# A change to a kernel

A Trainium2 kernel in raw Bass. Each change is traced through the code before it is run; then its result is given, and at the end why.

## The inputs

From the reference program:

~~~python
D_MODEL = 1024
BATCH = 1
SEQ = 1024
DEPTH = 2
DEC_BATCH = 8
DEC_SEQ = 1
PAST_LEN = 2048
PAGE_SIZE = 128
HEAD_DIM = 64
CONV_WIDTH = 256
CONV_K = 3
MLA_HEADS = 8
Q_RANK = 256
KV_RANK = 128
QK_NOPE = 64
QK_ROPE = 32
V_DIM = 64
ROPE_THETA = 10000.0
Q_BLOCK = 128
MLSTM_HEADS = 4
MLSTM_DH = 64
MLSTM_WIDTH = MLSTM_HEADS * MLSTM_DH
MLSTM_CHUNK = 64
MIX_WIDTH = CONV_WIDTH + MLA_HEADS * V_DIM + MLSTM_WIDTH
N_MIX_HEADS = MIX_WIDTH // HEAD_DIM
N_IN = 3 * CONV_WIDTH + Q_RANK + KV_RANK + QK_ROPE + 4 * MLSTM_WIDTH + 2 * MLSTM_HEADS
N_GROUPS = 4
EXPERTS_PER_GROUP = 8
N_EXPERTS = N_GROUPS * EXPERTS_PER_GROUP
TOP_K = 2
D_EXPERT = 256
MOE_BLOCK = 128
D_PLE = 256
DN_ALPHA = (2 * DEPTH) ** 0.25
DN_BETA = (8 * DEPTH) ** -0.25
LN_EPS = 1e-5
RMS_EPS = 1e-6
kernel_name = "hymba_conv_mla_mlstm_hmoe_step"
~~~

The reference program's inputs, by name, type and shape:

~~~text
x_prompt: float32 [1, 1024, 1024]
x_sample: float32 [8, 1, 1024]
cache_ckv: float32 [2, 160, 128, 128]
cache_krope: float32 [2, 160, 128, 32]
state_conv: float32 [2, 8, 2, 256]
state_mlstm_C: float32 [2, 8, 4, 64, 64]
state_mlstm_n: float32 [2, 8, 4, 64]
state_mlstm_m: float32 [2, 8, 4]
page_table: int32 [8, 16]
p_prompt: float32 [2, 1, 1024, 256]
p_sample: float32 [2, 8, 1, 256]
ln0_g: float32 [1024]
ln0_b: float32 [1024]
w_in: float32 [2, 1024, 2216]
conv_w: float32 [2, 3, 256]
q_norm_g: float32 [2, 256]
w_uq: float32 [2, 256, 768]
kv_norm_g: float32 [2, 128]
w_ukv: float32 [2, 128, 1024]
mlstm_gate_b: float32 [2, 8]
mix_norm_g: float32 [2, 1024]
w_out: float32 [2, 1024, 1024]
ln1_g: float32 [2, 1024]
ln1_b: float32 [2, 1024]
w_group: float32 [2, 1024, 4]
b_group: float32 [2, 4]
w_expert: float32 [2, 1024, 32]
b_expert: float32 [2, 32]
e_gate: float32 [2, 32, 1024, 256]
e_up: float32 [2, 32, 1024, 256]
e_down: float32 [2, 32, 256, 1024]
w_pe: float32 [2, 256, 1024]
w_pg: float32 [2, 1024, 1024]
ln2_g: float32 [2, 1024]
ln2_b: float32 [2, 1024]
~~~

## The kernel

This version passes the check below. Parts that the changes do not touch are left out, as marked.

~~~python
from contextlib import ExitStack, nullcontext
import concourse.bass as bass
from concourse import mybir
F32 = mybir.dt.float32
I32 = mybir.dt.int32
ALU = mybir.AluOpType
ACT = mybir.ActivationFunctionType
AX = mybir.AxisListType
ds = bass.ds
P = 128
D = 1024
KC = D // P
SEQ, DECB, PAST = 1024, 8, 2048
DEPTH = 2
TP = SEQ // P
NT = TP + 1
# ... lines 17 to 32 left out
SCALE = float(QK) ** -0.5
PAGES, PAGE = PAST // P, P
# ... lines 35 to 43 left out
class Steps:
    def __init__(self, eng, sem, turn, steps):
        self.eng, self.sem, self.base, self.steps, self.n = eng, sem, turn * steps, steps, 0
    def did(self, ins):
        self.n += 1
        ins.then_inc(self.sem, 1)
    def wait(self):
        self.eng.wait_ge(self.sem, self.base + self.n)
    def end(self):
        assert self.n == self.steps, (self.n, self.steps)
# ... lines 54 to 60 left out
    def sb(self, name, shape, dt=F32):
        return self.ctx.enter_context(self.nc.sbuf_tensor(name, shape, dt))
    def ps(self, name, shape, dt=F32):
        return self.ctx.enter_context(self.nc.psum_tensor(name, shape, dt))
    def sem(self, name):
        s = self.ctx.enter_context(self.nc.semaphore(name))
        self.sems.append(s.num)
        return s
# ... lines 69 to 82 left out
def of_layer(ap, layer):
    inner = "abcd"[:len(ap.shape) - 1]
    return ap[ds(layer, 1)].rearrange(f"l {' '.join(inner)} -> (l {inner[0]}) {' '.join(inner[1:])}")
def row_of_layer(ap, layer):
    return ap[ds(layer, 1), :].broadcast_to([P, ap.shape[1]])
def layer_norm_steps(dve, st, x, stats, mv, rstd_in, hold):
# ... lines 89 to 91 left out
    dve.memset(hold, 0.0)
    st.did(dve.bn_aggr(mv, stats[:, :, :]))
    st.wait()
    st.did(dve.tensor_scalar(rstd_in, mv[:, 1:2], LN_EPS, None, ALU.add))
LX = KVR
class PagedCache:
    COUNTS = (32, 9 * H, 3 * TP)
    assert sum(COUNTS) == DECB * PAGES
    def __init__(self, ph):
        self.table = ph.sb("pc_table", [1, DECB * PAGES], I32)
        self.ckv = ph.sb("pc_ckv", [P, DECB * PAGES, LX])
        self.kr = ph.sb("pc_kr", [P, DECB * PAGES, ROPE])
        self.table_loaded = ph.sem("table_loaded")
        self.pages_loaded = [ph.sem(f"pages_loaded{i}") for i in range(3)]
    def load(self, eng, d, layer, first, count, phase):
        n_phys = d["cache_ckv"].shape[1]
        with eng.Fori(0, count) as p:
            page = eng.value_load(self.table[0:1, ds(first + p, 1)], min_val=0, max_val=n_phys - 1)
            eng.dma_start(self.ckv[:, ds(first + p, 1), 0:KVR].rearrange("k o n -> k (o n)"),
                          d["cache_ckv"][ds(layer, 1), ds(page, 1)].rearrange("l g k n -> (l g k) n")).then_inc(self.pages_loaded[phase], 16)
            eng.dma_start(self.kr[:, ds(first + p, 1), :].rearrange("k o n -> k (o n)"),
                          d["cache_krope"][ds(layer, 1), ds(page, 1)].rearrange("l g k n -> (l g k) n")).then_inc(self.pages_loaded[phase], 16)
# ... lines 114 to 119 stand in the diff
assert ZCOLS * SGROUPS * SBANKS == N_IN and DECB <= SROWS
def stream_and_project(nc, d, layer, ident):
    w_tok, row = d["sb_weight"], d["sb_row"]
    entry = layer is None
    following = 0 if entry else (layer + 1) % DEPTH
    assert NT % R_SLOTS == 0
    with Phase(nc) as ph:
        name = "en" if entry else "co"
        w = ph.sb(f"{name}_w", [P, KC, N_IN])
        xT = ph.sb(f"{name}_xT", [P, 2, KC, P])
        z = ph.sb(f"{name}_z", [P, 2, N_IN])
        g = ph.sb(f"{name}_g", [P, D])
        b = ph.sb(f"{name}_b", [P, D])
        base = ph.sb(f"{name}_base", [P, R_SLOTS, D])
        o = ph.sb(f"{name}_o", [P, R_SLOTS, D])
        stats = ph.sb(f"{name}_stats", [P, 2, 6])
        mv = ph.sb(f"{name}_mv", [P, 2, 2])
# ... lines 137 to 142 stand in the diff
            zero_stored = d["sw"]["zero_stored"]
        else:
            r1 = ph.sb("co_r1", [P, R_SLOTS, D])
            r2 = ph.sb("co_r2", [P, R_SLOTS, D])
            gathered = [d["sw"][f"gathered{i}"] for i in range(R_SLOTS)]
        tp = [ph.ps(f"{name}_tp{i}", [P, 4, P]) for i in range(2)]
        zp = [ph.ps(f"{name}_zp{i}", [P, 512]) for i in range(NZ)]
# ... lines 150 to 157 stand in the diff
        with nc.Block() as block:
            @block.sync
            def _(sp):
                def load(t):
# ... lines 162 to 173 stand in the diff
                    with projecting(sp):
                        if t < TP:
                            sp.wait_ge(z_ready, NZ * (t + 1))
                            sp.dma_start(d["Z"][ds(PAD + t * P, P)], z[:, t % 2, :]).then_inc(z_stored[t % 2], 16)
                        else:
                            sp.wait_ge(z_ready, NZ * TP + SBANKS)
                            for j in range(SGROUPS):
                                cols = slice(j * SBANKS * ZCOLS, (j + 1) * SBANKS * ZCOLS)
                                sp.dma_start(d["Z"][PAD + SEQ:PAD + SEQ + SROWS, cols],
                                             z[j * SROWS:(j + 1) * SROWS, t % 2, 0:SBANKS * ZCOLS]).then_inc(z_stored[t % 2], 16)
                with projecting(sp):
                    sp.wait_ge(z_stored[0], 16 * (NT // 2 + SGROUPS))
                    sp.wait_ge(z_stored[1], 16 * (NT // 2))
                    sp.sem_inc(z_ended, 1)
            @block.gpsimd
            def _(pool):
                if entry:
                    pool.memset(zero[:, :], 0.0).then_inc(zeroed, 1)
                    pool.wait_ge(zeroed, 1)
                    pool.dma_start(d["Z"][0:PAD], zero[0:PAD, :]).then_inc(zero_stored, 16)
                    pool.dma_start(d["XR"][XROWS - P:XROWS], zero[:, 0:D]).then_inc(zero_stored, 16)
                    pool.dma_start(d["YR"][XROWS - P:XROWS], zero[:, 0:D]).then_inc(zero_stored, 16)
                    pool.dma_start(d["Y"][SEQ:ROWS], zero[:, 0:D]).then_inc(zero_stored, 16)
# ... lines 197 to 203 stand in the diff
                    if t == TP:
                        pool.memset(r1[:, s, :], 0.0).then_inc(zeroed, 1)
                        pool.memset(r2[:, s, :], 0.0).then_inc(zeroed, 1)
                        pool.wait_ge(zeroed, 2)
# ... lines 208 to 213 stand in the diff
                    pe.wait_ge(o_ready, t + 1)
                    if t >= 1:
                        pe.wait_ge(xT_ready, 2 * t)
                    for c in range(KC):
                        last = pe.transpose(tp[c // 4][:, c % 4, :], o[:, t % R_SLOTS, c::KC], ident[:, :])
                        if c % 4 == 3:
                            last.then_inc(tp_done, 1)
                def samples_projected(t):
                    pe.wait_ge(xT_ready, 2 * t + 2)
                    for n in range(SBANKS):
                        pe.wait_ge(z_ready, NZ * (t - 1) + n + 1)
                        for c in range(KC):
                            for j in range(SGROUPS):
                                c0 = (j * SBANKS + n) * ZCOLS
                                last = pe.matmul(zp[n][j * SROWS:(j + 1) * SROWS, 0:ZCOLS], xT[:, t % 2, c, 0:SROWS], w[:, c, c0:c0 + ZCOLS],
                                                 start=(c == 0), stop=(c == KC - 1), skip_group_check=True)
                        last.then_inc(z_done, 1)
# ... lines 231 to 238 stand in the diff
                                pe.wait_ge(z_ready, NZ * (t - 1) + n + 1)
                            for c in range(KC):
                                last = pe.matmul(zp[n][:, 0:cn], xT[:, t % 2, c, :], w[:, c, c0:c0 + cn],
                                                 start=(c == 0), stop=(c == KC - 1))
                            last.then_inc(z_done, 1)
                    samples_projected(TP)
            @block.scalar
            def _(act):
                def root(t):
# ... lines 248 to 253 stand in the diff
                        act.dma_start(d["y_all"][rows(t)], o[:, t % R_SLOTS, :]).then_inc(stored[t % R_SLOTS], 16)
                def copy_transposes(t):
                    for n in range(2):
# ... lines 257 to 282 stand in the diff
                            for n in range(SBANKS):
                                act.wait_ge(z_done, NZ * t + n + 1)
                                act.activation(z[:, t % 2, n * ZCOLS:(n + 1) * ZCOLS], zp[n][:, 0:ZCOLS], ACT.Copy).then_inc(z_ready, 1)
                for s in range(R_SLOTS):
                    act.wait_ge(stored[s], 16 * (NT // R_SLOTS))
            @block.vector
            def _(dve):
                def sum_and_variance(t):
                    s, r = t % R_SLOTS, t // R_SLOTS
                    st = Steps(dve, a_steps, t, 4 if entry else 6)
                    dve.wait_ge(loaded[s], 16 * (r + 1))
                    acc = base[:, s, :]
                    if not entry:
                        dve.wait_ge(gathered[s], 32 * (NT // R_SLOTS) * layer + 32 * (r + 1))
                        for k, rk in ((0, r1), (1, r2)):
                            st.did(dve.scalar_tensor_tensor(acc, rk[:, s, :], w_tok[:, k, t:t + 1], acc, ALU.mult, ALU.add))
                            st.wait()
                    layer_norm_steps(dve, st, acc, stats, mv[:, t % 2, :], ve[:, t % 2:t % 2 + 1], hold[:, :])
# ... lines 301 to 328 stand in the diff
        turn(2 * r + 1, 1, r, False, False)
        turn(2 * r + 2, 0, r + 1, False, False)
    turn(NT - 2, 1, (NT - 2) // 2, False, False)
    turn(NT - 1, 0, (NT - 1) // 2, False, True)
def mla_prepare(nc, d, layer, ident, cache):
    with Phase(nc) as ph:
        wuq = ph.sb("mp_wuq", [P, 2, H * QK])
        wukv = ph.sb("mp_wukv", [P, H, NOPE + VD])
        wuk = ph.sb("mp_wuk", [P, H, NOPE])
        wuv = ph.sb("mp_wuv", [P, H, VD])
        gq = ph.sb("mp_gq", [P, QR])
        gkv = ph.sb("mp_gkv", [P, KVR])
        zq = ph.sb("mp_zq", [P, NT, MLA_COLS])
        trig = ph.sb("mp_trig", [P, NT, 2 * HALF])
        sq = ph.sb("mp_sq", [P, QR])
        ss = ph.sb("mp_ss", [P, 2])
        ms = ph.sb("mp_ms", [P, 2])
        sd = ph.sb("mp_sd", [P, 2])
        rs = ph.sb("mp_rs", [P, 2])
        cqn = ph.sb("mp_cqn", [P, QR])
        ckvn = ph.sb("mp_ckvn", [P, 2, KVR])
        kpad = ph.sb("mp_kpad", [P, 2, QK])
        t4 = ph.sb("mp_t4", [P, 4, H, HALF])
# ... lines 352 to 362 left out
        w_loaded, g_loaded, z_loaded, z_first = ph.sem("w_loaded"), ph.sem("g_loaded"), ph.sem("z_loaded"), ph.sem("z_first")
        q_stored, kv_stored, c_stored = ph.sem2("q_stored"), ph.sem2("kv_stored"), ph.sem2("c_stored")
        squares, ms_ready, sd_ready = ph.sem("squares"), ph.sem("ms_ready"), ph.sem("sd_ready")
        w_split, lat_ready, tp_done = ph.sem("w_split"), ph.sem("lat_ready"), ph.sem("tp_done")
# ... lines 367 to 370 left out
        with nc.Block() as block:
            @block.sync
            def _(sp):
                sp.dma_start(zq[:, 0, :], d["Z"][PAD:PAD + P, C_Q:C_Q + MLA_COLS]).then_inc(z_first, 16)
                sp.dma_start(gq[:, :], row_of_layer(d["q_norm_g"], layer)).then_inc(g_loaded, 16)
                sp.dma_start(gkv[:, :], row_of_layer(d["kv_norm_g"], layer)).then_inc(g_loaded, 16)
                sp.dma_start(trig[:, :, :], d["c_trig"].rearrange("(t p) n -> p t n", p=P)).then_inc(g_loaded, 16)
                sp.dma_start(wuq[:, :, :], of_layer(d["w_uq"], layer).rearrange("(k p) n -> p k n", k=2)).then_inc(w_loaded, 16)
                sp.dma_start(wukv[:, :, :].rearrange("p h n -> p (h n)"), of_layer(d["w_ukv"], layer)).then_inc(w_loaded, 16)
# ... lines 380 to 382 left out
                cache.load(sp, d, layer, 0, cache.COUNTS[0], 0)
            def of_tile(buf, t, c0, c1):
                return buf[:, ds(t, 1), c0:c1].rearrange("p t n -> p (t n)")
            @block.scalar
            def _(act):
# ... lines 388 to 401 left out
                def turn(t, s, r, first, last_tile):
# ... lines 403 to 416 left out
                    act.dma_start(of_layer(d["ckv_all"], layer)[rows(t)], ckvn[:, s, :]).then_inc(kv_stored[s], 16)
                    act.dma_start(of_layer(d["krope_all"], layer)[rows(t)], kpad[:, s, NOPE:]).then_inc(c_stored[s], 16)
# ... lines 419 to 424 left out
                act.wait_ge(w_loaded, 32)
# ... lines 426 to 435 left out
            def _(dve):
                NORM_STEPS, ROTATE_STEPS = 10, 7
                def normalise(t, s, r):
                    st = Steps(dve, n_steps, t, NORM_STEPS)
                    dve.wait_ge(squares, 2 * t + 2)
                    st.did(dve.tensor_scalar(ms[:, 0:1], ss[:, 0:1], 1.0 / QR, RMS_EPS, ALU.mult, ALU.add))
                    dve.tensor_scalar(ms[:, 1:2], ss[:, 1:2], 1.0 / KVR, RMS_EPS, ALU.mult, ALU.add).then_inc(ms_ready, 1)
                    dve.wait_ge(sd_ready, t + 1)
                    st.did(dve.reciprocal(rs[:, :], sd[:, :]))
                    st.wait()
                    dve.wait_ge(kv_stored[s], 16 * (3 * r + 1))
                    dve.wait_ge(c_stored[s], 16 * (r + 1))
                    st.did(dve.scalar_tensor_tensor(cqn[:, :], of_tile(zq, t, 0, QR), rs[:, 0:1], gq[:, :], ALU.mult, ALU.mult))
                    st.did(dve.scalar_tensor_tensor(ckvn[:, s, :], of_tile(zq, t, QR, QR + KVR), rs[:, 1:2], gkv[:, :], ALU.mult, ALU.mult))
                    cos, sin = of_tile(trig, t, 0, HALF), of_tile(trig, t, HALF, 2 * HALF)
                    k1, k2 = of_tile(zq, t, QR + KVR, QR + KVR + HALF), of_tile(zq, t, QR + KVR + HALF, MLA_COLS)
                    st.did(dve.tensor_tensor(k4[:, 0, :], k1, cos, ALU.mult))
                    st.did(dve.tensor_tensor(k4[:, 1, :], k2, sin, ALU.mult))
                    st.did(dve.tensor_tensor(k4[:, 2, :], k1, sin, ALU.mult))
                    st.did(dve.tensor_tensor(k4[:, 3, :], k2, cos, ALU.mult))
                    st.wait()
                    st.did(dve.tensor_tensor(kpad[:, s, NOPE:NOPE + HALF], k4[:, 0, :], k4[:, 1, :], ALU.subtract))
                    st.did(dve.tensor_tensor(kpad[:, s, NOPE + HALF:], k4[:, 2, :], k4[:, 3, :], ALU.add))
                    st.wait()
                    dve.sem_inc(lat_ready, 1)
                    st.end()
                def turn(t, s, r, first, last_tile):
                    st = Steps(dve, r_steps, t, ROTATE_STEPS)
# ... lines 464 to 468 left out
                    if not last_tile:
                        normalise(t + 1, 1 - s, r + s)
# ... lines 471 to 482 left out
                    st.did(dve.tensor_tensor(q1, t4[:, 0], t4[:, 1], ALU.subtract))
# ... lines 484 to 486 left out
                    st.end()
# ... lines 488 to 493 left out
                normalise(0, 0, 0)
                skewed_turns(dve, turn)
            @block.tensor
            def _(pe):
# ... lines 498 to 523 left out
                pe.wait_ge(w_loaded, 32)
# ... lines 525 to 527 left out
def attention(nc, d, layer, ident, cache):
# ... lines 529 to 534 left out
    with Phase(nc) as ph:
# ... lines 536 to 551 left out
        p_ready, tp_done, pT_dve, pT_act = ph.sem("p_ready"), ph.sem("tp_done"), ph.sem("pT_dve"), ph.sem("pT_act")
# ... lines 553 to 562 left out
        with nc.Block() as block:
            @block.sync
            def _(sp):
                sp.dma_start(mask[:, :], d["c_causal"]).then_inc(mask_loaded, 16)
                with sp.Fori(0, H // 2) as j:
                    for s in range(2):
# ... lines 569 to 573 left out
                        cache.load(sp, d, layer, cache.COUNTS[0] + 9 * head, 9, 1)
# ... lines 575 to 579 left out
            def _(pe):
# ... lines 581 to 589 left out
                def turn(j, last_turn):
                    for n, (s, qb) in enumerate(units):
                        pe.wait_ge(p_ready, j * n_units + n + 1)
                        for g, blocks in enumerate(groups[n]):
# ... lines 594 to 604 left out
                        for g, blocks in enumerate(groups[n]):
# ... lines 606 to 617 left out
            def _(dve):
# ... lines 619 to 631 left out
                def turn(j, last_turn):
                    st = Steps(dve, steps, j, 3 * n_units)
                    st.base = st.base + 4
                    for n, (s, qb) in enumerate(units):
                        for g, blocks in enumerate(groups[n]):
# ... lines 637 to 651 left out
                first = Steps(dve, steps, 0, 4)
                for n in range(2):
                    maximum(first, 0, n)
                first.end()
                pair_turns(dve, turn)
            @block.scalar
            def _(act):
# ... lines 659 to 661 left out
                def exponentials(j, n):
                    s, qb = units[n % n_units]
                    act.wait_ge(mx_ready, j * n_units + n + 1)
                    act.activation(probs[:, n % 2, 0:(qb + 1) * P], sc[n % 2][:, 0:(qb + 1) * P], ACT.Exp,
                                   bias=nmx[:, n % 2:n % 2 + 1], scale=SCALE, accum_out=total[:, n % 2:n % 2 + 1]).then_inc(p_ready, 1)
                def turn(j, last_turn):
                    for n, (s, qb) in enumerate(units):
                        for g, blocks in enumerate(groups[n]):
# ... lines 670 to 685 left out
            def _(pool):
# ... lines 687 to 700 left out
                with pool.Fori(0, TP) as t:
                    st = Steps(pool, cv, t, 9)
# ... lines 703 to 710 left out
                    st.end()
# ... lines 712 to 714 left out
                pool.dma_start(of_layer(d["conv_p"], layer), u[P - 2:P, 2, :]).then_inc(cv_state, 16)
# ... lines 716 to 720 left out
                pool.dma_start(u[0:DECB, 0:2, :], of_layer(d["state_conv"], layer)).then_inc(cv_in, 16)
                pool.wait_ge(cv_in, IN_ALL * (layer + 1))
                st = Steps(pool, cv, TP, 7)
                st.base = 9 * TP
# ... lines 725 to 728 left out
                pool.dma_start(of_layer(d["conv_s"], layer), u[0:DECB, 1:3, :]).then_inc(cv_state, 16)
# ... lines 730 to 734 left out
def mlstm_prompt(nc, d, layer, ident, cache, sample):
    with Phase(nc) as ph:
# ... lines 737 to 781 left out
        v_steps, x_free, scaled, tp_done = ph.sem("v_steps"), ph.sem("x_free"), ph.sem("scaled"), ph.sem("tp_done")
# ... lines 783 to 793 left out
        with nc.Block() as block:
            @block.sync
            def _(sp):
                sp.dma_start(gz[:, :, :], d["Z"][PAD:PAD + SEQ, C_MI:C_MI + 2 * NH].rearrange("(c p) n -> p c n", p=P)).then_inc(loaded0, 16)
                sp.dma_start(gbias[:, :], row_of_layer(d["mlstm_gate_b"], layer)).then_inc(loaded0, 16)
# ... lines 799 to 802 left out
                sample.load(sp, d, layer)
                with sp.Fori(0, TP // 2) as r:
                    for s in range(2):
# ... lines 806 to 808 left out
                        cache.load(sp, d, layer, cache.COUNTS[0] + cache.COUNTS[1] + 3 * t, 3, 2)
                sp.wait_ge(final, 1)
                sp.dma_start(of_layer(d["C_p"], layer).rearrange("h v e -> v h e"), cT[0:DH, :, :]).then_inc(out_done, 16)
                sp.dma_start(of_layer(d["n_p"], layer).rearrange("(o h) e -> o h e", o=1), cT[DH:VX, :, :]).then_inc(out_done, 16)
                sp.dma_start(of_layer(d["m_p"], layer).rearrange("(h o) -> h o", o=1), m[:, SEQ - 1:SEQ]).then_inc(out_done, 16)
# ... lines 814 to 835 left out
                def transposes(t, s, r):
                    pe.wait_ge(x_loaded[s], 16 * (r + 1))
                    pe.wait_ge(scaled, t + 1)
                    for h in range(NH):
                        last = pe.matmul(pa[:, h, :], headrow[:, h, :], a[:, ds(t * P, P)], start=True, stop=True)
                    last.then_inc(a_done, 1)
                    for h in range(NH):
                        pe.transpose(pg[0][0:DH, h * P:(h + 1) * P], x[:, s, h * DH:(h + 1) * DH], ident[:, :])
                    for h in range(NH):
                        pe.transpose(pg[1][0:DH, h * P:(h + 1) * P], qs[:, s, h, :], ident[:, :])
                    for h in range(NH):
                        last = pe.transpose(pg[2][0:DH, h * P:(h + 1) * P], ks[:, s, h, :], ident[:, :])
                    last.then_inc(tp_done, 1)
# ... lines 849 to 872 left out
            def _(dve):
                g = Steps(dve, g_steps, 0, 29)
# ... lines 875 to 888 left out
                g.did(dve.tensor_tensor(c1, u, c1, ALU.subtract))
# ... lines 890 to 896 left out
                g.did(dve.scalar_tensor_tensor(f, f, 0.0, c1, ALU.min, ALU.subtract))
# ... lines 898 to 909 left out
                g.did(dve.tensor_tensor(a[:, :], b[:, :], m[:, :], ALU.subtract))
                g.did(dve.tensor_tensor(rows4[:, 0, :], gi[:, :], b[:, :], ALU.subtract))
# ... lines 912 to 923 left out
                g.end()
# ... lines 925 to 927 left out
                def scale(v, t, s, r):
                    wi, ws = (cols[:, k, ds(t, 1), :].rearrange("p c h -> p (c h)") for k in (1, 2))
                    xq, xk, xv = (x[:, s, i * MW:(i + 1) * MW].rearrange("p (h n) -> p h n", h=NH) for i in range(3))
                    dve.wait_ge(x_loaded[s], 16 * (r + 1))
                    dve.wait_ge(n_done, t + 1)
                    v.did(dve.tensor_scalar(ks[:, s], xk, DH ** -0.5, None, ALU.mult))
                    v.did(dve.tensor_tensor(qs[:, s], xq, wi.unsqueeze(2).broadcast_to([P, NH, DH]), ALU.mult))
                    v.did(dve.tensor_copy(vx[:, s, :, 0:DH], xv))
                    v.wait()
                    v.did(dve.tensor_tensor(vw[:, s], vx[:, s], ws.unsqueeze(2).broadcast_to([P, NH, VX]), ALU.mult))
                    v.wait()
                    dve.sem_inc(scaled, 1)
# ... lines 940 to 944 left out
                def turn(t, s, r, last_chunk):
                    v = Steps(dve, v_steps, t, TURN)
                    v.base = v.base + AHEAD
                    if not last_chunk:
                        scale(v, t + 1, 1 - s, r + s)
# ... lines 950 to 975 left out
                scale(Steps(dve, v_steps, 0, AHEAD), 0, 0, 0)
                decay_and_keys(0, 0)
                chunks(dve, turn)
                v = Steps(dve, v_steps, TP, 2)
                v.base = 9 * TP
# ... lines 981 to 988 left out
            def _(act):
# ... lines 990 to 1002 left out
                act.activation(rows4[:, 3, :], m[:, :], ACT.Exp, scale=-1.0).then_inc(g_act, 1)
# ... lines 1004 to 1006 left out
                def ahead(t, s):
# ... lines 1008 to 1012 left out
                    for h in range(NH):
                        last = act.activation(dd[:, s, h, :], e[:, s, h, :], ACT.Exp, bias=cols[:, 0, ds(t, 1), h])
# ... lines 1015 to 1028 left out
class StepInputs:
# ... lines 1030 to 1036 left out
    def load(self, eng, d, layer):
        z = d["Z"][PAD + SEQ:PAD + SEQ + DECB]
        for c0, w, src in ((G_Q, DH, z[:, C_MQ:C_MQ + MW].rearrange("b (h n) -> b h n", h=NH)),
                           (G_K, DH, z[:, C_MK:C_MK + MW].rearrange("b (h n) -> b h n", h=NH)),
                           (G_I, 1, z[:, C_MI:C_MI + NH].rearrange("b (h o) -> b h o", o=1)),
                           (G_F, 1, z[:, C_MI + NH:C_MI + 2 * NH].rearrange("b (h o) -> b h o", o=1)),
                           (G_N, DH, of_layer(d["state_mlstm_n"], layer)),
                           (G_M, 1, of_layer(d["state_mlstm_m"], layer).rearrange("b (h o) -> b h o", o=1)),
                           (G_BI, 1, d["mlstm_gate_b"][ds(layer, 1), 0:NH].unsqueeze(2).broadcast_to([DECB, NH, 1])),
                           (G_BF, 1, d["mlstm_gate_b"][ds(layer, 1), NH:].unsqueeze(2).broadcast_to([DECB, NH, 1]))):
            eng.dma_start(self.g[:, c0:c0 + w], src).then_inc(self.loaded, 16)
        eng.dma_start(self.v[:, :], z[:, C_MV:C_MV + MW].rearrange("b (q n) -> b q n", n=VR)).then_inc(self.loaded, 16)
        eng.dma_start(self.o[:, :], z[:, C_MO:C_MO + MW].rearrange("b (q n) -> b q n", n=VR)).then_inc(self.loaded, 16)
        eng.dma_start(self.rep[:, :], d["c_rep"]).then_inc(self.loaded, 16)
        eng.dma_start(self.C[:, :, :].rearrange("p v n -> p (v n)"),
                     of_layer(d["state_mlstm_C"], layer).rearrange("b h (g v) n -> (b h g) (v n)", g=VG)).then_inc(self.loaded, 16)
WGU_B, WD_B = 2 * KC * DE * 4, 2 * D * 4
# ... lines 1054 to 1057 left out
R_WPE = R_WPG + KC * ROW_B
# ... lines 1059 to 1062 left out
R_LOW = R_WR + KC * (4 + 32) * 4
# ... lines 1064 to 1066 left out
R_Y = R_WOUT + KC * ROW_B
# ... lines 1068 to 1075 left out
class OutputInputs:
    def __init__(self, nc, ph):
        place = Place(nc, FIXED_TOP - R_END)
        self.place = place
        self.wout = place.at("op_wout", R_WOUT, [P, KC, D])
# ... lines 1081 to 1083 left out
        self.free_below = place.base + R_WOUT
        self.mixg_loaded, self.wout_loaded, self.y_loaded = ph.sem("mixg_loaded"), ph.sem("wout_loaded"), ph.sem2("y_loaded")
    def load_weights(self, eng, d, layer, buf, src, loaded):
        eng.dma_start(buf[:, :, :].rearrange("p k n -> p (k n)"), of_layer(d[src], layer).rearrange("(p k) n -> p (k n)", k=KC)).then_inc(loaded, 16)
    def load_y(self, eng, d, t):
        eng.dma_start(self.y[:, t % 2, :], d["Y"][rows(t)]).then_inc(self.y_loaded[t % 2], 16)
    def load_first(self, eng, d, layer):
        eng.dma_start(self.mixg[:, :], row_of_layer(d["mix_norm_g"], layer)).then_inc(self.mixg_loaded, 16)
        eng.dma_start(self.g1[:, :], row_of_layer(d["ln1_g"], layer)).then_inc(self.mixg_loaded, 16)
# ... lines 1093 to 1095 left out
class SampleInputs:
    def __init__(self, ph):
        self.wukv = ph.sb("sa_wukv", [P, H, NOPE + VD])
        self.qTs = ph.sb("sa_qT", [QK, H, DECB])
        self.cn = ph.sb("sa_cn", [P, KVR])
# ... lines 1101 to 1107 left out
    def clear(self, pool):
        pool.memset(self.cn[:, :], 0.0).then_inc(self.cleared, 1)
# ... lines 1110 to 1113 left out
    def load(self, eng, d, layer):
        eng.dma_start(self.wukv[:, :, :].rearrange("p h n -> p (h n)"), of_layer(d["w_ukv"], layer)).then_inc(self.loaded, 16)
        eng.dma_start(self.qTs[:, :, :], d["QT"][:, :, SEQ:SEQ + DECB].rearrange("h p n -> p h n")).then_inc(self.loaded, 16)
        eng.dma_start(self.krn[:, :], of_layer(d["krope_all"], layer)[SEQ:SEQ + DECB]).then_inc(self.loaded, 16)
        eng.wait_ge(self.cleared, 5)
        eng.dma_start(self.cn[0:DECB, :], of_layer(d["ckv_all"], layer)[SEQ:SEQ + DECB]).then_inc(self.loaded, 16)
        for j in range(4):
            for g in range(2):
                b = 4 * g + j
                eng.dma_start(self.own[32 * j:32 * j + H, g, :], d["c_own"][:, b * H:(b + 1) * H].rearrange("k h -> h k"), allow_slow_non_contiguous=True).then_inc(self.loaded, 16)
# ... lines 1124 to 1126 left out
def sample_attention(nc, d, layer, ident, cache, step, sample, out):
    BH = DECB * H
    ckv, kr = cache.ckv, cache.kr
    wukv, qTs, cn, krn, own = sample.wukv, sample.qTs, sample.cn, sample.krn, sample.own
    qlat, qrd, krnT = sample.qlat, sample.qrd, sample.krnT
    NCH = PAGES + 1
    place = {r: n for n, r in enumerate(SA_ROUNDS)}
    with Phase(nc) as ph:
        S = ph.sb("sa_S", [P, 2, SK])
# ... lines 1136 to 1153 left out
        prep, q_ready, tp_done, out_dve, out_act = (ph.sem(n) for n in ("prep", "q_ready", "tp_done", "out_dve", "out_act"))
# ... lines 1155 to 1159 left out
        with nc.Block() as block:
            @block.sync
            def _(sp):
                step.load(sp, d, layer)
# ... lines 1164 to 1171 left out
            def _(pe):
                def turned(r):
                    kind, i = SA_ROUNDS[r]
                    g, n = divmod(i, 4)
                    for j in range(4):
                        if r:
                            pe.wait_ge((out_dve, out_act)[j % 2], (3 if j % 2 == 0 else 2) * (r - 1) + j // 2 + 1)
                        for c in range(4):
                            if kind == "T":
                                src = ckv[:, (4 * g + j) * PAGES + 4 * n + c, :]
                            else:
                                src = S[:, i, (4 * j + c) * P:(4 * j + c + 1) * P]
                            last = pe.transpose(tpb[j][:, c, :], src, ident[:, :])
# ... lines 1185 to 1211 left out
                def weighted(g):
# ... lines 1213 to 1217 left out
                    for k in range(NCH):
                        for j in range(4):
                            src = cn[:, :] if k == PAGES else ckv[:, (4 * g + j) * PAGES + k, :]
                            last = pe.matmul(misc[32 * j:32 * j + 32, 0:KVR], pT[:, k, 32 * j:32 * j + 32], src,
# ... lines 1222 to 1227 left out
                pe.transpose(misc[:, 0:DECB], cn[0:DECB, :], ident[0:DECB, 0:DECB])
# ... lines 1229 to 1265 left out
            def _(dve):
                st = Steps(dve, steps, 0, 0)
# ... lines 1268 to 1338 left out
            def _(act):
# ... lines 1340 to 1355 left out
                def exponentials(g):
                    act.wait_ge(mx_ready, g + 1)
                    act.activation(S[:, g, 0:PAST + DECB], S[:, g, 0:PAST + DECB], ACT.Exp, bias=nmx[:, g:g + 1], scale=SCALE,
# ... lines 1359 to 1374 left out
class Place:
    def __init__(self, nc, base):
        self.nc, self.base = nc, base
    def at(self, name, offset, shape, dt=F32):
        return self.nc.alloc_sbuf_tensor_at(name, shape, dt, offset=self.base + offset)
# ... lines 1380 to 1398 left out
def mix_route_experts(nc, d, layer, ident, step, out):
# ... lines 1400 to 1402 left out
    with Phase(nc) as ph:
# ... lines 1404 to 1411 left out
        mv = ph.sb("op_mv", [P, 2])
# ... lines 1413 to 1417 left out
        before = ph.sb("ro_before", [P, P])
# ... lines 1419 to 1454 left out
        assert nc.sbuf_base <= place.base, (nc.sbuf_base, place.base)
        hT = place.at("op_hT", R_HT, [P, NT, KC, P])
        wpg = place.at("op_wpg", R_WPG, [P, KC, D])
# ... lines 1458 to 1461 left out
        wr = place.at("op_wr", R_WR, [P, KC, NR])
# ... lines 1463 to 1468 left out
        wgu = [place.at(f"ex_wgu{s}", o, [P, 2, KC, DE]) for s, o in enumerate(slot_at)]
        wd = [place.at(f"ex_wd{s}", o + WGU_B, [P, 2, D]) for s, o in enumerate(slot_at)]
        xe = h1[:, 0:SLOTS, :]
        xT = place.at("ex_xT", R_HT + SLOT_B, [P, 2, KC, P])
# ... lines 1473 to 1492 left out
        x_ready, var_ready, xd_done, h1_ready = (ph.sem(n) for n in ("x_ready", "var_ready", "xd_done", "h1_ready"))
# ... lines 1494 to 1500 left out
        stored = ph.sem2("stored")
        slot_free, tp_done, xT_dve, gu_done = (ph.sem(n) for n in ("slot_free", "tp_done", "xT_dve", "gu_done"))
# ... lines 1503 to 1509 left out
        with nc.Block() as block:
            @block.sync
            def _(sp):
                def load_x(t):
                    sp.dma_start(h1[:, t, :], d["y_all"][rows(t)]).then_inc(x_loaded[t % 2], 16)
                def load_p(t):
                    sp.dma_start(pp[:, t % 2, :], of_layer(d["p_all"], layer)[rows(t)]).then_inc(p_loaded[t % 2], 16)
                load_x(0)
                sp.dma_start(b1[:, :], row_of_layer(d["ln1_b"], layer)).then_inc(c_loaded, 16)
                for buf, src in ((rb[:, :], row_of_layer(d["b_route"], layer)),
                                 (wr[:, :, :].rearrange("p k n -> p (k n)"), of_layer(d["w_route"], layer).rearrange("(p k) n -> p (k n)", k=KC))):
                    sp.dma_start(buf, src).then_inc(r_loaded, 16)
                load_x(1)
                for t in range(NT - 2):
# ... lines 1524 to 1530 left out
                    if t == 1:
                        sp.wait_ge(s_ready, 1)
                        sp.dma_start(d["Y"][SEQ:SEQ + DECB, CONVW + H * VD:].rearrange("b (q n) -> b q n", n=VR), ysm[:, :]).then_inc(s_out, 16)
                        sp.dma_start(of_layer(d["C_s"], layer).rearrange("r (g m) -> (r g) m", g=VG), step.C[:, :, :].rearrange("p v n -> p (v n)")).then_inc(s_out, 16)
                        sp.dma_start(of_layer(d["n_s"], layer), n1[0:P:VG, :]).then_inc(s_out, 16)
                        sp.dma_start(of_layer(d["m_s"], layer).rearrange("(r o) -> r o", o=1), msc[0:P:VG, 10:11]).then_inc(s_out, 16)
                    if t == 2:
                        for buf, src in ((wpe[:, :, :].rearrange("p k n -> p (k n)"), of_layer(d["w_pe"], layer).rearrange("(p k) n -> p (k n)", k=2)),
                                         (idx[:, :], d["c_idx"]), (valid[:, :], d["c_valid"]), (before[:, :], d["c_before"]), (part[:, :], d["c_part"])):
                            sp.dma_start(buf, src).then_inc(r_loaded, 16)
# ... lines 1541 to 1553 left out
                def load_weights(e, s):
                    for n, w in enumerate(("e_gate", "e_up")):
                        sp.dma_start(wgu[s][:, n].rearrange("p k n -> p (k n)"),
                                     d[w][ds(layer, 1), ds(e, 1)].rearrange("l e (p k) n -> (l e p) (k n)", k=KC)).then_inc(loaded[s], 16)
# ... lines 1558 to 1595 left out
            def _(pe):
                def y_turned(t):
# ... lines 1598 to 1601 left out
                    for c in range(KC):
                        last = pe.transpose(typ[c // 4][:, c % 4, :], y[:, t % 2, c::KC], ident[:, :])
# ... lines 1604 to 1611 left out
                def outputs(t):
# ... lines 1613 to 1618 left out
                    if t == TP:
                        sample_product(op[0], hT[:, t], wout, KC).then_inc(o_done, 2)
                        return
                    for n in range(2):
                        for c in range(KC):
                            last = pe.matmul(op[n][:, :], hT[:, t, c, :], wout[:, c, n * 512:(n + 1) * 512], start=(c == 0), stop=(c == KC - 1))
                        last.then_inc(o_done, 1)
                def h_turned(t):
# ... lines 1627 to 1630 left out
                    for c in range(KC):
                        last = pe.transpose(tph[c // 4][:, c % 4, :], h1[:, t, c::KC], ident[:, :])
                        if c % 4 == 3:
                            last.then_inc(th_done, 1)
                def logits(t):
# ... lines 1636 to 1640 left out
                    for c in range(KC):
                        last = pe.matmul(lp[:, 0:NR], hT[:, t, c, :], wr[:, c, :], start=(c == 0), stop=(c == KC - 1))
# ... lines 1643 to 1650 left out
                def gates(t):
# ... lines 1652 to 1657 left out
                    if t == TP:
                        sample_product(gpair[t % 2][0], hT[:, t], wpg, KC).then_inc(g_done, 2)
                        return
                    for n in range(2):
                        for c in range(KC):
                            last = pe.matmul(gpair[t % 2][n][:, :], hT[:, t, c, :], wpg[:, c, n * 512:(n + 1) * 512], start=(c == 0), stop=(c == KC - 1))
# ... lines 1664 to 1710 left out
                def transposes(b, s, r):
                    pe.wait_ge(loaded[s], 64 * (r + 1))
                    pe.wait_ge(xT_dve, 2 * b + 2)
                    for c in range(KC):
                        last = pe.transpose(tpe[c // 4][:, c % 4, :], xe[:, s, c::KC], ident[:, :])
                        if c % 4 == 3:
                            last.then_inc(tp_done, 1)
                def turn(now, before, after):
                    if now:
                        b, s, r = now
                        pe.wait_ge(xT_dve, 2 * b + 4)
                        for c in range(KC):
                            last = pe.matmul(gu[s % 2], xT[:, s % 2, c, :], wgu[s][:, :, c, :], start=(c == 0), stop=(c == KC - 1))
# ... lines 1724 to 1744 left out
            def _(act):
                def sample_step():
# ... lines 1747 to 1754 left out
                    act.activation(col(15), col(10), ACT.Exp, scale=-1.0).then_inc(s_acts, 1)
# ... lines 1756 to 1770 left out
                def root(t):
                    act.wait_ge(var_ready, t + 1)
                    act.activation(dx1[:, :], vx[:, :], ACT.Sqrt).then_inc(xd_done, 1)
# ... lines 1774 to 1779 left out
                for t in range(NT):
# ... lines 1781 to 1784 left out
                    root(t)
# ... lines 1786 to 1815 left out
                for s in range(2):
                    act.sem_inc(stored[s], 16)
                act.wait_ge(tab_loaded, 16)
                used = act.value_load(tab[0:1, TOTAL:TOTAL + 1], min_val=0, max_val=BLOCKS)
                def turn(now, before, after):
# ... lines 1821 to 1824 left out
                    if before:
# ... lines 1826 to 1829 left out
                        act.wait_ge(stored[1 - s0 % 2], 16 * (k + s0 % 2 + 1))
                        act.dma_start(d["YR"][ds(row, P)], ye[:, s0 % 2, :]).then_inc(stored[s0 % 2], 16)
# ... lines 1832 to 1834 left out
                act.wait_ge(stored[0], 16 * ((used + 1) // 2) + 16)
                act.wait_ge(stored[1], 16 * (used // 2) + 16)
                act.sem_inc(last_stored, 1)
            @block.vector
            def _(dve):
                TT, TS = dve.tensor_tensor, dve.tensor_scalar
                st = Steps(dve, steps, 0, 0)
                def sample_step():
                    C, v, o = step.C, step.v, step.o
                    z = Steps(dve, s_steps, 0, 34)
# ... lines 1845 to 1858 left out
                    do(TT(col(5), col(3), col(5), ALU.subtract))
# ... lines 1860 to 1863 left out
                    do(dve.scalar_tensor_tensor(col(7), col(1), 0.0, col(5), ALU.min, ALU.subtract))
                    do(TT(col(9), col(7), m0, ALU.add))
                    do(TT(col(10), col(9), col(0), ALU.max))
                    do(TT(col(11), col(0), col(10), ALU.subtract))
                    do(TT(col(12), col(9), col(10), ALU.subtract))
# ... lines 1869 to 1890 left out
                    z.end()
# ... lines 1892 to 1923 left out
                def layer_normed(t):
                    dve.wait_ge(x_ready, 2 * t + 2)
                    layer_norm_steps(dve, st, h1[:, t, :], stats, mv[:, :], vx[:, :], hold[:, :])
                    st.wait()
                    dve.sem_inc(var_ready, 1)
# ... lines 1929 to 1931 left out
                    st.did(TS(h1[:, t, :], h1[:, t, :], mv[:, 0:1], rx[:, 0:1], ALU.subtract, ALU.mult))
# ... lines 1933 to 1963 left out
                q = Steps(dve, r_steps, 0, 0)
# ... lines 1965 to 1971 left out
                do(TT(gd[:, :, :], lg, bt(m1[:, :], NG), ALU.subtract))
# ... lines 1973 to 1994 left out
                do(TT(m1[:, :], f1[:, :], m1[:, :], ALU.subtract))
# ... lines 1996 to 2046 left out
                do(TT(start[:, :], incl[:, :], cnt[:, :], ALU.subtract))
                do(TT(bstart[:, :], bincl[:, :], nb[:, :], ALU.subtract))
# ... lines 2049 to 2058 left out
                do(TT(ty[:, :], start[:, :], bstart[:, :], ALU.subtract))
# ... lines 2060 to 2076 left out
                def turn(now, before, after):
# ... lines 2078 to 2083 left out
                    if before:
                        b0, s0, r0 = before
                        dve.wait_ge(stored[s0 % 2], 16 * (SLOTS // 2 * r0 + s0 // 2 + 1))
# ... lines 2087 to 2151 left out
PLAIN = ["cache_ckv", "cache_krope", "state_conv", "state_mlstm_C", "state_mlstm_n", "state_mlstm_m", "page_table",
         "ln0_g", "ln0_b", "w_in", "conv_w", "q_norm_g", "w_uq", "kv_norm_g", "w_ukv", "mlstm_gate_b", "mix_norm_g",
# ... lines 2154 to 2185 left out
~~~

## The check

Each version is built for the chip and then run in the instruction-level simulator with its race detector on. The run must end, and the outputs must be finite and agree with the reference within bounds. A version can fail by a data race, a semaphore race, a deadlock, NaN or inf, wrong values, a read of memory that it has not written, or a refusal by the build. The simulator fills memory that was never written with NaN and refuses most reads of bytes that still belong to an earlier tile.

## Change 1, to the kernel above

~~~diff
--- before.py
+++ after.py
@@ -114,6 +114,7 @@
 Z_CHUNKS = [(c, min(512, N_IN - c)) for c in range(0, N_IN, 512)]
 NZ = len(Z_CHUNKS)
 R_SLOTS = 3
+TURN_AT = 2
 SROWS, SGROUPS = 32, 4
 SBANKS = 2
 ZCOLS = N_IN // (SGROUPS * SBANKS)
@@ -137,6 +138,7 @@
         ve = ph.sb(f"{name}_ve", [P, 2])
         sd = ph.sb(f"{name}_sd", [P, 2])
         rs = ph.sb(f"{name}_rs", [P, 2])
+        shift = ph.sb(f"{name}_shift", [P, 2])
         hold = ph.sb(f"{name}_hold", [1, 1])
         if entry:
             zero = ph.sb("en_zero", [P, N_IN])
@@ -150,8 +152,8 @@
         gains, z_stored = ph.sem("gains"), ph.sem2("z_stored")
         loaded, stored = ([ph.sem(f"{n}{i}") for i in range(R_SLOTS)] for n in ("loaded", "stored"))
         w_loaded = [ph.sem(f"w_loaded{n}") for n in range(NZ)]
-        free, var_ready, sqrt_done, a_steps, b_steps, o_ready, o_free, zeroed = (
-            ph.sem(n) for n in ("free", "var_ready", "sqrt_done", "a_steps", "b_steps", "o_ready", "o_free", "zeroed"))
+        free, var_ready, sqrt_done, a_steps, b_steps, o_ready, zeroed, scale_ready, gained = (
+            ph.sem(n) for n in ("free", "var_ready", "sqrt_done", "a_steps", "b_steps", "o_ready", "zeroed", "scale_ready", "gained"))
         tp_done, xT_ready, z_done, z_ready, z_ended = (ph.sem(n) for n in ("tp_done", "xT_ready", "z_done", "z_ready", "z_ended"))
         def projecting(eng):
             return nullcontext() if entry else eng.If(layer + 1 < LAYERS)
@@ -162,12 +164,22 @@
                     if t >= R_SLOTS:
                         sp.wait_ge(free, t - R_SLOTS + 1)
                     sp.dma_start(base[:, t % R_SLOTS, :], d["x_all" if entry else "BASE"][rows(t)]).then_inc(loaded[t % R_SLOTS], 16)
-                for t in range(R_SLOTS):
+                def load_w(n):
+                    c0, cn = Z_CHUNKS[n]
+                    sp.dma_start(w[:, :, c0:c0 + cn], of_layer(d["w_in"], following).rearrange("(p k) n -> p k n", k=KC)[:, :, c0:c0 + cn]).then_inc(w_loaded[n], 16)
+                load(0)
+                for buf, which in ((g, "g"), (b, "b")):
+                    src = d[f"ln0_{which}"].partition_broadcast(P) if entry else row_of_layer(d[f"ln2_{which}"], layer)
+                    sp.dma_start(buf[:, :], src).then_inc(gains, 16)
+                with projecting(sp):
+                    load_w(0)
+                for t in range(1, R_SLOTS):
                     load(t)
-                    if t == 0:
-                        for buf, which in ((g, "g"), (b, "b")):
-                            src = d[f"ln0_{which}"].partition_broadcast(P) if entry else row_of_layer(d[f"ln2_{which}"], layer)
-                            sp.dma_start(buf[:, :], src).then_inc(gains, 16)
+                    with projecting(sp):
+                        load_w(t)
+                with projecting(sp):
+                    for n in range(R_SLOTS, NZ):
+                        load_w(n)
                 for t in range(NT):
                     if t + R_SLOTS < NT:
                         load(t + R_SLOTS)
@@ -197,7 +209,7 @@
                     pool.dma_start(d["Z"][PAD + SEQ + SROWS:PAD + ROWS], zero[0:P - SROWS, :]).then_inc(zero_stored, 16)
                     pool.wait_ge(zero_stored, 80)
                     return
-                for t in range(NT):
+                def gather(t):
                     m, s = P if t < TP else DECB, t % R_SLOTS
                     if t >= R_SLOTS:
                         pool.wait_ge(free, t - R_SLOTS + 1)
@@ -208,6 +220,8 @@
                     for k, r in ((0, r1), (1, r2)):
                         pool.indirect_dma_start(r[0:m, s, :], None, d["YR"], bass.IndirectOffsetOnAxis(ap=row[0:m, k, t:t + 1], axis=0),
                                                 bounds_check=XROWS - P - 1, oob_is_err=True).then_inc(gathered[s], 16)
+                for t in range(NT):
+                    gather(t)
             @block.tensor
             def _(pe):
                 def transposes(t):
@@ -231,8 +245,10 @@
                 with projecting(pe):
                     transposes(0)
                     for t in range(TP):
-                        transposes(t + 1)
+                        pe.wait_ge(xT_ready, 2 * t + 2)
                         for n, (c0, cn) in enumerate(Z_CHUNKS):
+                            if n == TURN_AT:
+                                transposes(t + 1)
                             if t == 0:
                                 pe.wait_ge(w_loaded[n], 16)
                             else:
@@ -248,6 +264,13 @@
                     if t < NT:
                         act.wait_ge(var_ready, t + 1)
                         act.activation(sd[:, t % 2:t % 2 + 1], ve[:, t % 2:t % 2 + 1], ACT.Sqrt).then_inc(sqrt_done, 1)
+                def normalise(t):
+                    if t < NT:
+                        s, k = t % R_SLOTS, t % 2
+                        act.wait_ge(scale_ready, t + 1)
+                        if t >= R_SLOTS:
+                            act.wait_ge(stored[s], 16 * (t // R_SLOTS))
+                        act.activation(o[:, s, :], base[:, s, :], ACT.Identity, bias=shift[:, k:k + 1], scale=rs[:, k:k + 1]).then_inc(free, 1)
                 def store(t):
                     if t < NT:
                         act.wait_ge(o_ready, t + 1)
@@ -257,26 +280,23 @@
                         act.wait_ge(tp_done, 2 * t + n + 1)
                         act.activation(xT[:, t % 2, 4 * n:4 * n + 4, :], tp[n][:, :, :], ACT.Copy).then_inc(xT_ready, 1)
                 root(0)
-                with projecting(act):
-                    for n, (c0, cn) in enumerate(Z_CHUNKS):
-                        act.dma_start(w[:, :, c0:c0 + cn], of_layer(d["w_in"], following).rearrange("(p k) n -> p k n", k=KC)[:, :, c0:c0 + cn]).then_inc(w_loaded[n], 16)
-                root(1)
+                normalise(0)
                 store(0)
                 with projecting(act):
                     copy_transposes(0)
-                act.sem_inc(o_free, 1)
+                root(1)
+                normalise(1)
                 for t in range(NT):
-                    if t + 1 < NT:
-                        with projecting(act):
-                            copy_transposes(t + 1)
-                        act.sem_inc(o_free, 1)
+                    store(t + 1)
                     root(t + 2)
-                    store(t + 1)
+                    normalise(t + 2)
                     with projecting(act):
                         if t >= 2:
                             act.wait_ge(z_stored[t % 2], 16 * (t // 2))
                         if t < TP:
                             for n, (c0, cn) in enumerate(Z_CHUNKS):
+                                if n == TURN_AT:
+                                    copy_transposes(t + 1)
                                 act.wait_ge(z_done, NZ * t + n + 1)
                                 act.activation(z[:, t % 2, c0:c0 + cn], zp[n][:, 0:cn], ACT.Copy).then_inc(z_ready, 1)
                         else:
@@ -301,28 +321,31 @@
                     st.wait()
                     dve.sem_inc(var_ready, 1)
                     st.end()
-                def normalise(t):
-                    s, k = t % R_SLOTS, t % 2
-                    st = Steps(dve, b_steps, t, 3)
+                def scale(t):
+                    k = t % 2
+                    st = Steps(dve, b_steps, t, 1)
                     dve.wait_ge(sqrt_done, t + 1)
                     st.did(dve.reciprocal(rs[:, k:k + 1], sd[:, k:k + 1]))
                     st.wait()
-                    if t >= R_SLOTS:
-                        dve.wait_ge(o_free, t - R_SLOTS + 1)
-                        dve.wait_ge(stored[s], 16 * (t // R_SLOTS))
-                    st.did(dve.tensor_scalar(o[:, s, :], base[:, s, :], mv[:, k, 0:1], rs[:, k:k + 1], ALU.subtract, ALU.mult))
-                    st.wait()
-                    dve.sem_inc(free, 1)
-                    st.did(dve.tensor_tensor(o[:, s, :], o[:, s, :], g[:, :], ALU.mult))
-                    st.wait()
+                    dve.scalar_tensor_tensor(shift[:, k:k + 1], mv[:, k, 0:1], -1.0, rs[:, k:k + 1], ALU.mult, ALU.mult).then_inc(scale_ready, 1)
+                    st.end()
+                def gain(t):
+                    s = t % R_SLOTS
+                    dve.wait_ge(free, t + 1)
+                    if t == 0:
+                        dve.wait_ge(gains, 32)
+                    dve.tensor_tensor(o[:, s, :], o[:, s, :], g[:, :], ALU.mult).then_inc(gained, 1)
+                    dve.wait_ge(gained, t + 1)
                     dve.tensor_tensor(o[:, s, :], o[:, s, :], b[:, :], ALU.add).then_inc(o_ready, 1)
-                    st.end()
                 sum_and_variance(0)
-                dve.wait_ge(gains, 32)
+                scale(0)
+                gain(0)
                 for t in range(1, NT):
                     sum_and_variance(t)
-                    normalise(t - 1)
-                normalise(NT - 1)
+                    if t > 1:
+                        gain(t - 1)
+                    scale(t)
+                gain(NT - 1)
 def skewed_turns(eng, turn):
     turn(0, 0, 0, True, False)
     with eng.Fori(0, (NT - 3) // 2) as r:
~~~

### Trace

1. The hunks, in diff order.
   - `TURN_AT = 2` is new.
   - `shift` [P,2] is a new SBUF buffer.
   - Semaphore `o_free` goes; `scale_ready` and `gained` come.
   - SP now loads `w` (`load_w`), interleaved with `load` and the `g`, `b` loads.
   - Pool's loop body becomes `gather(t)`.
   - PE moves `transposes(t + 1)` inside the chunk loop, before n = 2.
   - ACT gains `normalise`, which writes `o` from `base`, `shift`, `rs` and increments `free`; its order is rebuilt.
   - DVE's `normalise` splits into `scale` and `gain`.

2. Constants. N_IN = 768+256+128+32+1024+8 = 2216, so NZ = 5 (four chunks of 512 and one of 168) and TURN_AT lies inside the range. `R_SLOTS` = 3 is below NZ: `load_w` gets 0; then 1, 2; then 3, 4. Each chunk is loaded once, and each `w_loaded[n]` gets 16, which PE awaits at t = 0. `shift` adds 8 bytes per partition. The semaphore count grows by one.

3. New operands. `act.activation(o, base, ACT.Identity, bias=shift[:, k:k+1], scale=rs[:, k:k+1])` takes [P,1] fp32 pointers. The Trainium skill (ScalarE: Activation LUTs) states that scale and bias may be per-partition pointers and the result is func(scale*in + bias). `shift` is mean * -1 * rs, so the result is (x - mean) * rs, the same value up to rounding. All operands are in SBUF. `scalar_tensor_tensor` with scalar -1.0 and two [P,1] tensors has an ordinary form.

4. Does `scale` read settled data? `mv` and `ve` are complete, because `sum_and_variance` ends with `st.wait()`. `reciprocal` follows `sqrt_done` >= t+1. Its b_steps wait is base t + 1, before `shift` reads `rs`. `st.end()` sees n = 1 against steps 1. ACT awaits `scale_ready` >= t+1, and that increment sits on the `shift` instruction itself, after `rs` completed. Both pointers are written before their first read.

5. Reuse of the two-deep columns. DVE order is sum0, scale0, gain0; sum1, scale1; sum2, gain1, scale2; sum3, gain2, scale3; and so on to sum8, gain7, scale8, gain8.
   - Can scale(2) overwrite `rs[0]`/`shift[0]` while ACT normalise(0) reads them? gain(0) waited for `free` >= 1, set by that activation. For scale(3), gain(1) waited for `free` >= 2.
   - `mv[1]`, rewritten in sum(3), was read by scale(1)'s last instruction, which has no DVE wait of its own. gain(1) awaits `free` >= 2, and ACT reached that only after `scale_ready` >= 2, so the read is done.
   - `sd[0]`, rewritten by root(2), follows ACT's normalise(0), which waited for `scale_ready` 1, later than the reciprocal's wait.
   - `ve[0]` in sum(2) follows DVE's own `sqrt_done` wait in scale(0).

6. The `base` and `r1`/`r2` slots. `free` now comes from ACT when its read of `base` completes. Do the DVE readers of `base`, `r1`, `r2` also finish first? Their steps are waited before `var_ready`, which ACT passed in root(t). Thus load(3) and gather(3), on `free` >= 1, follow every reader of slot 0. A `loaded[s]` increment of the next round also follows DVE's wait for the earlier one through the same chain.

7. The `o` slots, where the removed `o_free` guarded PE's reads. ACT normalise(3) writes slot 0 in iteration 1. Besides ACT's own normalise(0), the earlier users of that slot are DVE gain(0), the store(0) DMA and PE transposes(0).
   - store(0) on ACT waited for `o_ready` >= 1, which covers gain's writes.
   - `stored[0]` >= 16 covers the DMA.
   - copy_transposes(0) waited for `tp_done` 1 and 2 on ACT, so PE is done.
   - A middle case: normalise(6), iteration 4, slot 0. transposes(3) is awaited by copy_transposes(3) in iteration 2. store(3), also issued in iteration 2, is covered by `stored[0]` >= 32.
   - The last case: normalise(8), iteration 6, slot 2. copy_transposes(5) ran in iteration 4, and `stored[2]` >= 32 covers store(5).
   With projection off, PE reads nothing. ACT program order thus replaces `o_free`.

8. Inside `gain`. The multiply awaits `free` >= t+1. The in-place add awaits `gained` >= t+1, needed because the VectorE page says its pipeline drain does not make a same-engine read-after-write safe. `o_ready` hangs on the add. `gains` >= 32 is awaited at t = 0, before the first read of `g`; `b` follows on the same engine.

9. PE and ACT around the move. At t = 0 PE waits `xT_ready` 2, does chunks 0 and 1, then transposes(1) (`o_ready` 2, `xT_ready` 2), giving `tp_done` 4. ACT copies z chunks 0 and 1, then awaits `tp_done` 3 and 4, then `z_done` 3. The orders match. At t = 7 transposes(8) and copy_transposes(8) bring `xT_ready` to 18, exactly what samples_projected(8) awaits.
   - Writing `xT[(t+1)%2]` while matmuls of t-1 read it: ACT awaited `z_done` 5t in iteration t-1, so they are complete.
   - The `tp` banks are each a full 2 KiB; PE refills them only after `xT_ready` 2(t+1), when both copies of tile t are done. The `zp` guards are unchanged. No PE write meets an ACT read in one bank.

10. Could the new order lock? Early trips: root(0) needs sum0; normalise(0) needs scale0, which needs sqrt 0; store(0) needs gain0. root(1) and normalise(1) need sum1 and scale1, neither behind gain1. In iteration 0, store(1) needs gain(1), placed after sum(2), whose load has no `free` wait. root(2) then needs sum2; normalise(2) needs scale2. In iteration 1, store(2) needs gain2 behind sum3, so load(3) and gather(3), both needing only `free` 1. In iteration 2, store(3) needs sum(4), so load(4), which SP issues after `z_ready` 5; ACT supplied that in iteration 0.
   Generally, store(t+1) needs load(t+2), whose preceding SP wait is `z_ready` 5(t-1), supplied in ACT iteration t-2. At the end, store(7) in iteration 6 needs sum(8): load(8) follows `z_ready` 25, from iteration 4. store(8) needs gain(8), whose `free` 9 comes from iteration 6. No cycle closes.

11. Shared semaphores. `scale_ready`, `gained` and `free` each have one compute engine as producer. Each `w_loaded[n]` has one DMA. A later increment of `stored[s]` is issued only after the wait on the earlier one. The final `stored` wait stays at 48, matching three stores per slot. Lines inside `gather` that are left out keep their order, since only the loop wrapper changes.

12. Weighing. No race, lock or value fault follows from the printed lines. The riskiest new access is ACT's write of `o[:, s, :]` with `o_free` gone; copy_transposes(t-3), earlier in ACT's order and waiting on `tp_done`, together with `stored[s]`, closes it. Remaining doubt concerns lines left out and the build's acceptance of the new operands. The forecast is a pass.

Verdict before the run: it passes the check (chance of passing: 89 in 100).

### Result

The version passed the check. It also gave the right result on a Trainium2 chip.

## Why change 1 passed

A near version failed with a data race:

~~~text
RaceCondition: Single-core race (core 0)
READ(en_xT) without proper synchronization with prior op WRITE(en_xT) which is Activation instruction #13, but this READ is only synchronized with Activation instructions through #11.
Prior Instruction I-683 : ACT Activation wait:S[tp_done]>=3 out=[dt.float32@en_xT_set+1024:[[2048, 128], [1, 512]]] in=[dt.float32@en_tp0_set:[[512, 128], [1, 512]], 0, 1, 0] func=ActivationFunctionType.Copy  update:S[xT_ready]++1
[cut]
~~~

From that version to this one:

~~~diff
--- before.py
+++ after.py
@@ -246,6 +246,5 @@
                     transposes(0)
                     for t in range(TP):
-                        if t == 0:
-                            pe.wait_ge(xT_ready, 2)
+                        pe.wait_ge(xT_ready, 2 * t + 2)
                         for n, (c0, cn) in enumerate(Z_CHUNKS):
                             if n == TURN_AT:
~~~

The place most easily broken is PE's read of `xT[:, t % 2, c, :]` in chunks 0 and 1. Before the change, `transposes(t + 1)` stood ahead of the chunk loop, and its `pe.wait_ge(xT_ready, 2 * t)`, taken with argument t + 1, gave `xT_ready` >= 2t + 2. That also covered the matmuls. With `TURN_AT = 2` this wait comes after two chunks, so the new `pe.wait_ge(xT_ready, 2 * t + 2)` must stand at the head of every tile.

The near version had it only for t = 0. At t = 1, chunk 0 then waited on `z_ready` >= 1. ACT increments that with the copy of tile 0's chunk 0, before `copy_transposes(1)`, so it proves nothing about tile 1's transposes.

The message fits: the prior write waits `tp_done` >= 3 and lands at `en_xT_set+1024`, slot 1, so it is the first copy of `copy_transposes(1)`. Counting ACT's activations and DMA starts from 1, that copy is #13 and tile 0's chunk 0 copy is #11. The reader is not printed; likely it is tile 1's chunk 0 matmul. With the wait at every t, `xT_ready` >= 4 covers both copies.

The rule comes from the code and the message: a wait orders only what precedes its increment.

The trace in hindsight. The forecast was right. Step 9 decides the case, but only partly: it gives the `xT_ready` 2 wait at t = 0 and the 18 for the last tile, and closes overwriting of `xT`. It never asks what orders the first two chunks' reads at t = 1 to 7, and step 1 leaves the new `pe.wait_ge(xT_ready, 2 * t + 2)` out of its list. That was the risk the near version met. Steps 7 and 10 recount correctly: `stored[0]` >= 32 at tile 6, and `z_ready` 25 ahead of load(8). The result settles the doubts of step 12 on build acceptance and the left-out lines for this check; the chip's right result is separate evidence.

To carry over. When a block that contains a semaphore wait is moved later in an engine's loop, list every instruction it used to precede and check, for a middle trip, which remaining wait covers each of their reads.
